# A change to a kernel

A Trainium2 kernel in raw Bass. Each change is traced through the code before it is run; then its result is given, and at the end why.

## The inputs

From the reference program:

~~~python
D_MODEL = 1024
BATCH = 1
SEQ = 2048
DEPTH = 1
DEC_BATCH = 8
DEC_SEQ = 4
PAST_LEN = 4096
PAGE_SIZE = 128
HEAD_DIM = 64
W_ATTN = D_MODEL // 2
N_HEADS_A = W_ATTN // HEAD_DIM
W_RG = D_MODEL - W_ATTN
N_RG_BLOCKS = 8
RG_BLOCK = W_RG // N_RG_BLOCKS
CONV_WIDTH = 4
RG_C = 8.0
Q_BLOCK = 128
N_GROUPS = 4
EXPERTS_PER_GROUP = 8
N_EXPERTS = N_GROUPS * EXPERTS_PER_GROUP
TOP_K = 2
D_EXPERT = D_MODEL // 2
EXPERT_BLOCK = 128
RMS_EPS = 1e-6
D_IN = 3 * W_ATTN + 2 * W_RG
SB_BIAS_NEAR = -2.0
SB_BIAS_FAR = -9.0
kernel_name = 'hymba_stickbreak_rglru_hmoe_step'
~~~

The reference program's inputs, by name, type and shape:

~~~text
x_prompt: float32 [1, 2048, 1024]
x_sample: float32 [8, 4, 1024]
cache_k: float32 [1, 320, 128, 8, 64]
cache_v: float32 [1, 320, 128, 8, 64]
state_conv: float32 [1, 8, 3, 512]
state_h: float32 [1, 8, 512]
page_table: int32 [8, 32]
c_prompt: float32 [1, 1024]
c_sample: float32 [8, 1024]
w_ada: float32 [1, 1024, 6144]
b_ada: float32 [1, 6144]
norm_mix: float32 [1, 1024]
norm_ffn: float32 [1, 1024]
w_in: float32 [1, 1024, 2560]
sb_bias: float32 [1, 8]
norm_attn: float32 [1, 8, 64]
conv_w: float32 [1, 4, 512]
conv_b: float32 [1, 512]
rg_wa: float32 [1, 8, 64, 64]
rg_ba: float32 [1, 512]
rg_wx: float32 [1, 8, 64, 64]
rg_bx: float32 [1, 512]
rg_lambda: float32 [1, 512]
norm_rg: float32 [1, 512]
w_out: float32 [1, 1024, 1024]
w_group: float32 [1, 1024, 4]
b_group: float32 [1, 4]
w_router: float32 [1, 1024, 32]
b_router: float32 [1, 32]
w1: float32 [1, 32, 1024, 512]
w3: float32 [1, 32, 1024, 512]
w2: float32 [1, 32, 512, 1024]
final_norm: float32 [1024]
~~~

## The kernel

This version passes the check below. Parts that the changes do not touch are left out, as marked.

~~~python
import math
from contextlib import ExitStack
import numpy as np
import concourse.bass as bass
from concourse import mybir
F32 = mybir.dt.float32
BF16 = mybir.dt.bfloat16
I32 = mybir.dt.int32
U32 = mybir.dt.uint32
ALU = mybir.AluOpType
ACT = mybir.ActivationFunctionType
AX_X = mybir.AxisListType.X
P = 128
D = 1024
KC = D // P
SEQ = 2048
BS, TS = 8, 4
NS = BS * TS
NTOK = SEQ + NS
PAST, PAGE = 4096, 128
NPAGES = PAST // PAGE
NPHYS = 320
H, DH = 8, 64
WA = H * DH
WR = D - WA
FC = WR // P
CONV = 4
RGC = 8.0
NG, EPG = 4, 8
# ... lines 30 to 38 stand in the diff
Y_PIECE = 204
Y_ROWS = NE * Y_PIECE
EPS = 1e-6
GRP = 512
# ... lines 43 to 56 left out
WCOL = {"q": 0, "k": WA, "v": 2 * WA, "xr": 3 * WA, "yb": 3 * WA + WR}
def ds(start, size):
    return bass.ds(start, size)
class Kit:
    def __init__(self, nc, stack, clears=True):
        self.nc, self.stack, self.sems = nc, stack, []
        if clears:
            stack.callback(self.clear)
    def sb(self, name, shape, dt=F32):
        return self.stack.enter_context(self.nc.sbuf_tensor(name, shape, dt))
    def ps(self, name, shape, dt=F32):
        return self.stack.enter_context(self.nc.psum_tensor(name, shape, dt))
    def sem(self, name):
        self.sems.append(self.nc.alloc_semaphore(name=name))
        return self.sems[-1]
    def clear(self):
# ... lines 73 to 78 stand in the diff
def modulation_phase(nc, io, keep, sems):
    with ExitStack() as stack:
        k = Kit(nc, stack)
        vec_rows = k.sb("vec_rows", [NVEC, P])
# ... lines 83 to 97 left out
        s_vec, s_c, s_st, s_small, s_bias, s_x = (k.sem(f"p1_{n}") for n in ("vec", "c", "st", "small", "bias", "x"))
        s_xs, s_sqs, s_rss, s_xns, s_xTs = (k.sem(f"p1_{n}") for n in ("xs", "sqs", "rss", "xns", "xTs"))
        s_slab = [k.sem(f"p1_slab{c}") for c in range(KC)]
        s_id, s_csig, s_cs, s_pt, s_ct, s_mm, s_rows, s_turn, s_el, s_sq, s_rs = (
            k.sem(f"p1_{n}") for n in ("id", "csig", "cs", "pt", "ct", "mm", "rows", "turn", "el", "sq", "rs"))
        ident, ones, cT = keep["ident"], keep["ones"], keep["cT"]
# ... lines 104 to 107 left out
        with nc.Block() as block:
            @block.sync
            def _(sp):
# ... lines 111 to 116 left out
                for part in ("xr", "yb", "q"):
                    at = slice(WCOL[part], WCOL[part] + 512)
                    sp.dma_start(keep["w_in"][:, :, at], w_in_d[:, :, at]).then_inc(sems[f"w_{part}"], 16)
            @block.gpsimd
            def _(pool):
                pool.memset(ident[:, :], 0.0)
# ... lines 123 to 126 left out
                pool.affine_select(out=ident[:, :], in_=ident[:, :], compare_op=ALU.not_equal, fill=1.0,
# ... lines 128 to 130 left out
                for n, name in enumerate(("rg_wa", "rg_wx")):
                    w = io[name][0].rearrange("(f two) c d -> two c f d", two=2)
                    for half in range(2):
                        at = slice(64 * half, 64 * half + 64)
                        pool.dma_start(keep["w_gate"][at, n, :, at], w[half]).then_inc(s_small, 16)
                pool.wait_ge(s_small, 64)
            @block.scalar
            def _(act):
                for name, (row, rows) in VEC_ROWS.items():
                    src = io[name][0]
                    if name in ("conv_w", "norm_attn"):
                        src = src.rearrange("j n -> (j n)")
                    act.dma_start(vec_rows[row:row + rows, :], src[0:rows * P].rearrange("(a p) -> a p", p=P)).then_inc(s_vec, 16)
# ... lines 144 to 147 left out
                act.activation(c_sig[:, :], c_rows[:, :], ACT.Sigmoid).then_inc(s_csig, 1)
# ... lines 149 to 167 left out
                act.activation(x_s[:, :], x_s[:, :], ACT.Copy, scale=ssq_s[:, 1:2]).then_inc(s_xns, 1)
            @block.tensor
            def _(pe):
# ... lines 171 to 176 left out
                pe.transpose(ps_t[:, 0:NVEC], vec_rows[:, :], ident[0:NVEC, 0:NVEC]).then_inc(s_pt, 1)
# ... lines 178 to 207 left out
                dve.tensor_copy(keep["h0"][:, :, :], ps_s[:, 96:128].rearrange("p (f n) -> p f n", f=FC))
# ... lines 209 to 268 left out
def projection_phase(nc, io, keep, sems):
    with ExitStack() as stack:
        k = Kit(nc, stack)
        x_t, ssq, rstd = keep["x_t"], keep["ssq"], keep["rstd"]
        xnT, xr, xc, ra, ig, yb = (keep[n] for n in ("xnT", "xr", "xc", "ra", "ig", "yb"))
# ... lines 274 to 289 left out
        ident, ones, vecT, modT, w_in = (keep[n] for n in ("ident", "ones", "vecT", "modT", "w_in"))
# ... lines 291 to 303 left out
        def at(name, g):
            return bank[(g * NJ + JOB[name]) % 8]
        rows = lambda name: io[name][0, 0].rearrange("(g j p) h d -> g p j (h d)", j=TPG, p=P)
        cols = lambda ap: ap.rearrange("(f p) (g t) -> g p f t", p=P, t=GRP)
        qT_d, kT_d, rgT_d = cols(io["qT_d"]), cols(io["kT_d"]), cols(io["rgT_d"])
        v_d, k_d = rows("v_prompt"), rows("k_prompt")
        with nc.Block() as block:
            @block.sync
            def _(sp):
# ... lines 313 to 315 left out
                def slabs(first, last):
                    for i in range(first, last):
                        at = 2 * D + 2 * D * (i // KC)
                        sp.dma_start(keep["slabs"][i], w_ada[i % KC, :, at:at + 2 * D]).then_inc(sems[f"slab{i}"], 16)
                for part in ("v", "k"):
                    at = slice(WCOL[part], WCOL[part] + 512)
# ... lines 322 to 531 left out
def sample_projection_phase(nc, io, keep, sems):
    with ExitStack() as stack:
# ... lines 534 to 537 left out
        xc, ra, ig, yb, gt, th, hs = (k.sb(f"{n}_s", [P, FC, NS]) for n in ("xc", "ra", "ig", "yb", "gt", "th", "hs"))
# ... lines 539 to 555 left out
        ident, ones, vecT, modT, w_in, cT = (keep[n] for n in ("ident", "ones", "vecT", "modT", "w_in", "cT"))
# ... lines 557 to 564 left out
        with nc.Block() as block:
            @block.sync
            def _(sp):
                for i in range(EARLY, 2 * KC):
                    if i >= EARLY + LOCAL:
                        sp.wait_ge(s["free"], i - EARLY - LOCAL + 1)
                    at = 2 * D + 2 * D * (i // KC)
                    sp.dma_start(slab[i], w_ada[i % KC, :, at:at + 2 * D]).then_inc(s_slab[i], 16)
                for group in range(2):
                    sp.wait_ge(s["mrow"], group + 1)
                    for b in range(4):
                        at = 2 * D * group + 512 * b
                        sp.dma_start(io["mod_d"][:, at:at + 512], mod_rows[32 * b:32 * b + 1 + BS, group, :]).then_inc(s["st"], 16)
                sp.wait_ge(s["lrow"], 2)
                sp.dma_start(io["conv_sample"][0].rearrange("b j n -> (b j) n"), conv_row[0:BS * (CONV - 1), :]).then_inc(s["st"], 16)
                sp.dma_start(io["conv_prompt"][0, 0], conv_row[BS * (CONV - 1):NCONV, :]).then_inc(s["st"], 16)
                sp.dma_start(io["h_sample"][0], h_row[0:BS, :]).then_inc(s["st"], 16)
                sp.dma_start(io["h_prompt"][0], h_row[BS:BS + 1, :]).then_inc(s["st"], 16)
                sp.wait_ge(s["st"], 192)
            @block.gpsimd
            def _(pool):
                b_ada = io["b_ada"]
                for group in range(2):
                    for b in range(4):
                        at = 2 * D + 2 * D * group + 512 * b
                        pool.dma_start(b_rows[32 * b:32 * b + 32, group, :], b_ada[:, at:at + 512].to_broadcast([32, 512])).then_inc(s["bias"], 16)
                pool.wait_ge(s["row"], 2)
# ... lines 592 to 595 left out
            def _(act):
                act.wait_ge(s["gp"], 1)
                act.activation(gt[:, :, :], gt[:, :, :], ACT.Sigmoid, scale=GELU_OUT).then_inc(s["sig"], 1)
                act.wait_ge(s["gate"], 1)
                for f in range(FC):
                    act.activation(ra[:, f, :], ps["g"][:, f * NS:f * NS + NS], ACT.Sigmoid, bias=vcol("rg_ba", f))
                    at = (FC + f) * NS
# ... lines 603 to 613 left out
                act.activation(v_row[:, :], ps["pv"][0:NS, :], ACT.Copy).then_inc(s["row"], 1)
# ... lines 615 to 619 left out
            def _(pe):
# ... lines 621 to 640 left out
                for n in range(2):
                    for f in range(FC):
                        at = (n * FC + f) * NS
# ... lines 644 to 650 left out
                pe.wait_ge(s["row"], 2)
# ... lines 652 to 660 left out
            def _(dve):
# ... lines 662 to 666 left out
                dve.nop().then_inc(s["row"], 1)
# ... lines 668 to 670 left out
                dve.tensor_copy(yb[:, :, :], part("yb"))
# ... lines 672 to 686 left out
                dve.tensor_tensor(gt[:, :, :], gt[:, :, :], yb[:, :, :], ALU.mult).then_inc(s["gp"], 1)
# ... lines 688 to 713 left out
                for t in range(TS):
                    before = keep["h0"][:, :, :] if t == 0 else h4[:, :, :, t - 1]
# ... lines 716 to 724 left out
                dve.tensor_tensor(hs[:, :, :], hs[:, :, :], yb[:, :, :], ALU.mult).then_inc(s["rg"], 1)
# ... lines 726 to 736 left out
def attention_phase(nc, io, keep, sems):
    PAIRS, TPAIRS, PPI = H // 2, NT // 2, 20
    ITEMS = [(pair, tp, c) for pair in range(PAIRS) for tp in range(TPAIRS) for c in range(tp // 2, -1, -1)]
    M = len(ITEMS)
    N = 4 * M
    PPC = 4
    CH = PPC * PAGE
    NY = PAST // CH
# ... lines 745 to 749 left out
    for n in range(TICKS):
        unit, p = place(n)
        if 2 <= n < N + 2:
            EVENTS.append((("turn", n - 2), "dve" if (n - 2) % 4 == 0 else "act"))
# ... lines 754 to 761 left out
        if p == 16 and unit in (0, NY):
            EVENTS.append((("new_scores", unit // NY), "act"))
        if p == 17 and 0 <= unit < NU:
            EVENTS.append((("scores", unit), "act"))
# ... lines 766 to 772 stand in the diff
        mask, identb = k.sb("mask", [P, P], BF16), k.sb("identb", [P, P], BF16)
        zeros = k.sb("zeros", [P, D // 2])
        take = [k.sb(f"take{i}", [P, GRP]) for i in range(4)]
        leave = [k.sb(f"leave{i}", [P, GRP]) for i in range(4)]
# ... lines 777 to 779 left out
        kp = [keep["w_out"][:, 0, PPC * i:PPC * i + PPC, :] for i in range(2)]
        vp = [keep["w_out"][:, 1, PPC * i:PPC * i + PPC, :] for i in range(2)]
# ... lines 782 to 792 left out
        o_row, o_sq = k.sb("o_row", [P, DH]), k.sb("o_sq", [P, DH])
        ssq = k.sb("s_ssq", [P, 2])
        zb = [k.ps(f"zb{i}", [P, GRP]) for i in range(3)]
        tb = [k.ps(f"tb{i}", [P, GRP]) for i in range(3)]
        ob = k.ps("ob", [P, 2, 2 * P])
        sob = k.ps("s_ob", [P, WA])
        s_set, s_z, s_lv, s_tk, s_in, s_sc, s_w, s_t, s_cd, s_ca, s_pv, s_o, s_fill = (
            k.sem(f"p4_{n}") for n in ("set", "z", "lv", "tk", "in", "sc", "w", "t", "cd", "ca", "pv", "o", "fill"))
        s_kq0, s_kq = k.sem("p4_kq_first"), [k.sem(f"p4_kq{i}") for i in range(2)]
        s_v = [k.sem(f"p4_v{i}") for i in range(2)]
        s_pg, s_small, s_vn, s_band, s_nb, s_sw, s_nw, s_spv, s_nv, s_so, s_os, s_rs, s_on = (
            k.sem(f"p5_{n}") for n in ("pg", "small", "vn", "band", "nb", "sw", "nw", "spv", "nv", "so", "os", "rs", "on"))
        s_kp = [k.sem(f"p5_k{i}") for i in range(2)]
        s_vp = [k.sem(f"p5_v{i}") for i in range(2)]
        ident, oT = keep["ident"], keep["oT"]
        cache = {name: io[name][0].rearrange("n p h d -> n p (h d)") for name in ("cache_k", "cache_v")}
        def item(n):
            pair, tp, c = ITEMS[n // 4]
            tile, par = n % 4 // 2, n % 2
            t = 2 * tp + tile
            return pair, t, c, par, (P * (t % TPG + 1) if c == t // TPG else GRP)
        def turned(eng, *name):
            eng.wait_ge(s_t, EVENT[name] + 1)
# ... lines 816 to 819 left out
        def bank(*name):
            return tb[EVENT[name] % 3]
        def page(eng, which, dst, sem, u, j):
            first = (4 * (u // NY) + j) * NPAGES + (NY - 1 - u % NY) * PPC
            for i in range(PPC):
                number = eng.value_load(pages[0:1, first + i:first + i + 1], min_val=0, max_val=NPHYS - 1)
                eng.dma_start(dst[:, i, :], cache[which][ds(number, 1)].rearrange("a p n -> (a p) n")).then_inc(sem, 16)
        with nc.Block() as block:
            @block.sync
            def _(sp):
                def load(pair, start=0):
                    i, rows = pair % 2, slice(P * pair, P * pair + P)
                    if pair >= 2:
                        sp.wait_ge(s_z, 4 * PPI * (pair - 1))
                    sp.dma_start(qT[i][:, start:], io["qT_d"][rows, start:]).then_inc(s_kq[i], 16)
                    sp.dma_start(kT[i][:, start:], io["kT_d"][rows, start:]).then_inc(s_kq[i], 16)
                    if pair >= 2:
                        sp.wait_ge(s_pv, PPI * (pair - 1))
                    sp.dma_start(vv[i][:, :, :], io["v_prompt"][0, 0].rearrange("(t p) h d -> p t (h d)", p=P)[:, :, rows]).then_inc(s_v[i], 16)
                def zero_rows(piece):
                    for half in range(2):
                        sp.dma_start(io[f"xs_d{half}"][piece * CAP:piece * CAP + G, :], zeros[0:G, :]).then_inc(s_fill, 16)
# ... lines 842 to 851 left out
                for j in range(4):
                    at = slice(32 * j, 32 * j + 32)
                    sp.dma_start(gain[at, :], io["norm_attn"][0].unsqueeze(1).to_broadcast([H, TS, DH])).then_inc(s_small, 16)
                    sp.dma_start(bias[at, :], io["sb_bias"][0].unsqueeze(1).unsqueeze(2).to_broadcast([H, TS, 1])).then_inc(s_small, 16)
# ... lines 856 to 878 left out
                sp.dma_start(keep["w_out"][:, 0, :, :], w_out_d[:, :, 0:512]).then_inc(sems["w_out0"], 16)
                turned(sp, "scores", NU - 1)
                sp.dma_start(keep["rowsS"][:, :, :], io["mod_d"][1:, :].unsqueeze(1).to_broadcast([BS, TS, 4 * D])).then_inc(sems["rows"], 16)
                sp.dma_start(keep["rowsP"][:, :, :], io["mod_d"][0:1, :].to_broadcast([P, 4 * D])).then_inc(sems["rows"], 16)
                sp.wait_ge(s_spv, PPC * NU)
                sp.dma_start(keep["w_out"][:, 1, :, :], w_out_d[:, :, 512:1024]).then_inc(sems["w_out1"], 16)
                sp.wait_ge(s_fill, 48 * NE)
            @block.gpsimd
            def _(pool):
# ... lines 888 to 910 left out
                for g in range(PPC * NU):
# ... lines 912 to 914 left out
                    for j in range(4):
                        at = (4 * (u // NY) + j) * NPAGES + (NY - 1 - u % NY) * PPC + i
                        number = pool.value_load(pages[0:1, at:at + 1], min_val=0, max_val=NPHYS - 1)
                        pool.dma_start(vp[g % 2][:, j, :], cache["cache_v"][ds(number, 1)].rearrange("a p n -> (a p) n")).then_inc(s_vp[g % 2], 16)
            @block.scalar
            def _(act):
                def turn(n):
                    _, t, c, par, cols = item(n)
                    m = n // 4
                    turned(act, "turn", n)
                    if m >= 2:
                        act.wait_ge(s_pv, m - 1)
                    act.activation(wT[m % 2][par][:, 0:cols // P, t % 2, :], bank("turn", n)[:, 0:cols].rearrange("p (j q) -> p j q", q=P),
                                   ACT.Copy).then_inc(s_ca, 1)
                def k_turn(u, p):
# ... lines 930 to 932 left out
                    act.activation(kTs[p // FC][:, p % FC, :], bank("k_turn", u, p)[:, :], ACT.Copy).then_inc(s_ca, 1)
                def w_turn(u):
# ... lines 935 to 937 left out
                    act.activation(s_wT[:, :, :], bank("w_turn", u)[:, :].rearrange("p (i q) -> p i q", i=PPC), ACT.Copy).then_inc(s_ca, 1)
                def scores(u):
# ... lines 940 to 944 left out
                    act.activation(s_take[:, :], z[:, :], ACT.Sigmoid, scale=SCALE, bias=bias[:, 0:1]).then_inc(s_ca, 1)
                def new_scores(hb):
# ... lines 947 to 953 left out
                    act.activation(take_n[:, :], z[:, 0:TS], ACT.Sigmoid, scale=SCALE, bias=bias[:, 0:1]).then_inc(s_ca, 1)
# ... lines 955 to 959 left out
                def outputs(m):
                    pair, tp, c = ITEMS[m]
                    if c == 0:
                        act.wait_ge(s_pv, m + 1)
                        act.activation(oT[:, pair, 2 * P * tp:2 * P * tp + 2 * P], ob[:, (pair * TPAIRS + tp) % 2, :], ACT.Copy).then_inc(s_o, 1)
                for n in range(TICKS + 1):
# ... lines 966 to 980 left out
                    if n < N:
                        pair, _, _, par, cols = item(n)
# ... lines 983 to 994 left out
            def _(dve):
                def first(n):
                    _, t, c, _, cols = item(n)
# ... lines 998 to 1003 left out
                def weights(n):
                    cols = item(n)[4]
# ... lines 1006 to 1008 left out
                def turn(n):
                    _, t, c, par, cols = item(n)
                    m = n // 4
                    turned(dve, "turn", n)
                    if m >= 2:
                        dve.wait_ge(s_pv, m - 1)
                    dve.tensor_copy(wT[m % 2][par][:, 0:cols // P, t % 2, :],
                                    bank("turn", n)[:, 0:cols].rearrange("p (j q) -> p j q", q=P)).then_inc(s_cd, 1)
# ... lines 1017 to 1058 left out
                def out(hb):
                    turned(dve, "out", hb)
                    src = bank("out", hb)[0:DH, 0:P].rearrange("d (j f two q) -> d two f j q", j=4, f=FC, two=2)
                    for par in range(2):
                        dst = keep["oT_new"][64 * par:64 * par + 64, :, :].rearrange("d f (b t) -> d f b t", b=BS)
                        last = dve.tensor_copy(dst[:, :, 4 * hb:4 * hb + 4, :], src[:, par])
                    last.then_inc(s_cd, 1)
                dve.memset(left_n[:, TS:], 1.0)
                first(0)
                for n in range(TICKS + 1):
# ... lines 1069 to 1087 left out
                    if n < N:
                        _, t, c, _, cols = item(n)
# ... lines 1090 to 1104 left out
            def _(pe):
# ... lines 1106 to 1111 left out
                def scores(m, tile):
                    pair, tp, c = ITEMS[m]
                    t = 2 * tp + tile
                    diagonal = c == tp // 2
                    cols = item(4 * m + 2 * tile)[4]
                    if m == 0 and tile == 0:
                        pe.wait_ge(s_kq0, 32)
                    elif (m == 2 if pair == 0 else m % PPI == 0) and tile == 0:
                        pe.wait_ge(s_kq[pair % 2], 32 * (pair // 2) + 32)
# ... lines 1121 to 1129 left out
                    if diagonal:
                        for par in range(2):
                            pe.matmul(zb[(n + par) % 3][:, cols - P:cols], identb[:, :], mask[:, :], start=False, stop=True).then_inc(s_z, 1)
                def turn(n):
                    cols = item(n)[4]
                    pe.wait_ge(s_w, n + 1)
                    to = free("turn", n)
                    for j in range(cols // P):
                        mm = pe.transpose(to[:, j * P:j * P + P], take[n % 4][:, j * P:j * P + P], ident[:, :])
                    mm.then_inc(s_t, 1)
                def values(m, half):
                    pair, tp, c = ITEMS[m]
# ... lines 1142 to 1144 left out
                    chunks = range(2 * half, min(2 * half + 2, cols1 // P))
                    if not chunks:
                        return
                    if half == 0:
                        if firsts:
                            if m:
                                pe.wait_ge(s_o, pair * TPAIRS + tp)
                            if tp == 0:
                                pe.wait_ge(s_v[pair % 2], 16 * (pair // 2) + 16)
# ... lines 1154 to 1207 left out
                def new_turn(hb):
                    pe.wait_ge(s_nw, hb + 1)
                    pe.transpose(free("new_turn", hb)[0:4 * TS, 0:P], wide_n[:, :, :].rearrange("p j t -> p (j t)"), ident[:, :]).then_inc(s_t, 1)
# ... lines 1211 to 1216 left out
                def out(hb):
                    pe.wait_ge(s_on, hb + 1)
                    pe.transpose(free("out", hb)[0:DH, 0:P], o_row[:, :], ident[:, :]).then_inc(s_t, 1)
# ... lines 1220 to 1244 left out
def router(nc, io, keep, sems, k):
    w_out = keep["w_out"]
    w_r = k.sb("w_r", [P, KC, RW])
    b_r = k.sb("b_r", [P, RW])
    o_sq, o_rs = k.sb("o_sq6", [P, FC, P]), k.sb("o_rs6", [P, FC, P])
# ... lines 1250 to 1254 left out
    t1, xT = mid[:, 2 * D:3 * D], mid[:, 3 * D:].rearrange("p (c n) -> p c n", c=KC)
    xn, nf_row = [high[:, D * i:D * i + D] for i in range(3)], high[:, 3 * D:]
    keep["o_sq"], keep["o_rs"] = o_sq, o_rs
# ... lines 1258 to 1273 left out
    hots = keep["rowsP"][:, 0:2, :].rearrange("p c n -> p (c n)")[:, 0:2 * NTL * NE].rearrange("p (t e) -> p t e", e=NE)
    adj = k.sb("adj", [P, 2 * NTL])
    ex4, sexp, e1, den = (k.sb(n, s) for n, s in (("ex4", [P, NTL, NG]), ("sexp", [P, NTL]), ("e1", [P, NTL]), ("den", [P, NTL])))
    tb, lb, cb = (keep["banks"][b] for b in (0, 1, 2))
    pb, xb = ([keep["banks"][b] for b in pair] for pair in ((3, 4), (5, 6)))
    s = {n: k.sem(f"p6_{n}") for n in (
        "wr", "small", "set", "cons",
        "oh", "or", "oT", "fe", "hd", "mm0", "mm1", "ev0", "ev1", "x1", "xs", "xn", "xT", "xe",
        "lg", "lc", "both", "cb", "dst", "gd", "ge")}
    sems["pre"] = k.sem("p6_pre")
    sems["placed"] = k.sem("p6_placed")
    sems["go"] = k.sem("p6_go")
    s_x, s_rg, s_st = ([k.sem(f"p6_{n}_{i}") for i in range(2)] for n in ("x", "rg", "st"))
    s_sc = [k.sem(f"p6_sc_{i}") for i in range(3)]
    ident, oT = keep["ident"], keep["oT"]
    gates = keep["gates"]
    rows = {P: keep["rowsP"], NS: keep["rowsS"]}
# ... lines 1291 to 1295 left out
    def sync(sp):
# ... lines 1297 to 1306 left out
        sp.dma_start(w_r[:, :, 0:NG], io["w_group"][0].rearrange("(c p) n -> p c n", p=P)).then_inc(s["wr"], 16)
        sp.dma_start(w_r[:, :, 8:RW], io["w_router"][0].rearrange("(c p) n -> p c n", p=P)).then_inc(s["wr"], 16)
        sp.dma_start(b_r[:, 0:NG], io["b_group"].to_broadcast([P, NG])).then_inc(s["small"], 16)
        sp.dma_start(b_r[:, 8:RW], io["b_router"].to_broadcast([P, NE])).then_inc(s["small"], 16)
# ... lines 1311 to 1317 stand in the diff
            if i + 2 < NTL:
                load_x(i + 2)
            if i >= 1 and i + 2 < NTL:
# ... lines 1321 to 1324 left out
    def gpsimd(pool):
# ... lines 1326 to 1337 left out
        for half in range(2):
# ... lines 1339 to 1343 left out
        def scatter(i):
# ... lines 1345 to 1347 left out
            for j in range(2):
                for half in range(2):
                    pool.indirect_dma_start(out=io[f"xs_d{half}"], out_offset=bass.IndirectOffsetOnAxis(ap=dest_u[0:n, i, j:j + 1], axis=0),
                                            in_=xn[i % 3][0:n, half * 512:half * 512 + 512], in_offset=None).then_inc(s_sc[i % 3], 16)
# ... lines 1352 to 1358 stand in the diff
        def heads_squared(i):
            t = i - 1
            if t > 0:
                act.wait_ge(s["oT"], t)
            act.activation(o_sq[:, :, :], oT[:, :, t * P:t * P + P], ACT.Square, scale=1.0 / math.sqrt(DH)).then_inc(s["oh"], 1)
        def heads_rooted(i):
            act.wait_ge(s["oT"], i)
            if i > 1:
                act.wait_ge(s["fe"], i - 1)
            act.activation(o_rs[:, :, :], tb[:, :].rearrange("p (f n) -> p f n", f=FC), ACT.Sqrt, bias=keep["eps"][:, 0:1]).then_inc(s["or"], 1)
# ... lines 1369 to 1374 left out
        def rows_turned(i):
            n = size[i]
            act.wait_ge(s["xT"], i + 1)
            if i > 0:
                act.wait_ge(s["lg"], i)
            for h in range(2):
                last = act.activation(xT[:, 4 * h:4 * h + 4, 0:n], xb[h][:, 0:4 * n].rearrange("p (c n) -> p c n", c=4), ACT.Copy)
            last.then_inc(s["xe"], 1)
# ... lines 1383 to 1395 left out
    def tensor(pe):
        def heads_summed(i):
# ... lines 1398 to 1401 left out
            pe.matmul(tb[:, :], heads[:, :], o_sq[:, :, :].rearrange("p f n -> p (f n)"), start=True, stop=True).then_inc(s["oT"], 1)
        def out_product(i, half):
# ... lines 1404 to 1408 left out
            else:
                pe.wait_ge(sems[f"w_out{half}"], 16)
# ... lines 1411 to 1419 left out
        def turn_rows(i):
            n = size[i]
            pe.wait_ge(s["xn"], i + 1)
            if i > 0:
                pe.wait_ge(s["xe"], i)
            for c in range(KC):
                mm = pe.transpose(xb[c // 4][:, (c % 4) * n:(c % 4) * n + n], xn[i % 3][0:n, c * P:c * P + P], ident[0:n, 0:n])
            mm.then_inc(s["xT"], 1)
        def logits(i):
            n = size[i]
            pe.wait_ge(s["xe"], i + 1)
# ... lines 1431 to 1458 left out
    def vector(dve):
# ... lines 1460 to 1471 left out
        def residual(i, half):
            n = size[i]
            cols = slice(half * 512, half * 512 + 512)
            dve.wait_ge(s[f"mm{half}"], i + 1)
            dve.tensor_tensor(t1[0:n, cols], pb[half][0:n, :], rows[n][0:n, R_GATE1, cols], ALU.mult).then_inc(s[f"ev{half}"], 1)
# ... lines 1477 to 1571 left out
        dve.tensor_scalar(place[:, :], cnt[:, :], 1.0 / G, float(G - 1) / G - 0.5 + 1.0 / (2 * G), ALU.mult, ALU.add)
# ... lines 1573 to 1580 left out
        dve.scalar_tensor_tensor(out=off[:, :], in0=place[:, :], scalar=-float(G), in1=cnt[:, :], op0=ALU.mult, op1=ALU.add)
        dve.tensor_tensor_scan(pick[:, :], ones_row[:, :], place[:, :], den[:, 0:1], ALU.mult, ALU.add)
        dve.drain()
        dve.tensor_scalar(off[:, :], off[:, :], float(G), None, ALU.add)
# ... lines 1585 to 1587 left out
        dve.tensor_scalar(pick[:, :], pick[:, :], float(G), 4.0 * G, ALU.mult, ALU.add)
# ... lines 1589 to 1614 left out
    def emptied(sp, which):
        if which == "oT":
            sp.wait_ge(s["fe"], NT)
        elif which == "w_out":
# ... lines 1619 to 1625 left out
        else:
            for b in range(3):
                sp.wait_ge(s_sc[b], 64 * len(range(b, NTL, 3)))
    return sync, gpsimd, scalar, tensor, vector, emptied
# ... lines 1630 to 1650 stand in the diff
        count = eng.alloc_register(f"blocks_{eng.engine.name}")
        eng.reg_mov(count, 0)
        for e in range(NE):
            blocks = blocks_of(eng, e)
            extra = before(e) if before else None
            with eng.Fori(0, blocks) as b:
                body(eng.snap(count, min_val=0, max_val=MAX_BLOCKS), e, b, extra)
                eng.reg_add(count, count, 1)
        return eng.snap(count, min_val=NE, max_val=MAX_BLOCKS)
    def sync(sp):
# ... lines 1661 to 1669 stand in the diff
                emptied(sp, "oT")
            if e == 2:
# ... lines 1672 to 1687 stand in the diff
        sp.dma_start(keep["x1_a"], x1_rows[:, 0:8, :]).then_inc(sems["x1_a"], 16)
        sp.dma_start(keep["x1_b"], x1_rows[:, 8:12, :]).then_inc(sems["x1_b"], 16)
        sp.reg_add(done, done, blocks_of(sp, NE - 2))
        hold(sp, s["y"], sp.snap(done, min_val=1, max_val=MAX_BLOCKS), s["sp"])
        sp.dma_start(keep["x1_c"], x1_rows[:, 12:16, :]).then_inc(sems["x1_c"], 16)
# ... lines 1693 to 1708 stand in the diff
            load(n, pool.snap(e * CAP + offs + b * G))
            store(n)
        n = experts(pool, body, before)
# ... lines 1712 to 1798 stand in the diff
    with ExitStack() as stack:
        k = Kit(nc, stack)
        keep["banks"] = [k.ps(f"bank7_{b}", [P, 512]) for b in range(7)]
        keep["y"] = k.sb("y7", [P, 2, XW])
        sems["st"] = k.sem("p7_st")
# ... lines 1804 to 1826 left out
def final_phase(nc, io, keep, sems):
    SETS, YS = 4, 6
    with ExitStack() as stack:
# ... lines 1830 to 1838 left out
        s = {n: k.sem(f"p8_{n}") for n in ("f", "dg", "mm", "x2", "sq", "out")}
        s_y = [k.sem(f"p8_y{i}") for i in range(YS)]
        s_st = [k.sem(f"p8_st{i}") for i in range(SETS)]
        rows = {P: keep["rowsP"], NS: keep["rowsS"]}
# ... lines 1843 to 1846 left out
        with nc.Block() as block:
# ... lines 1848 to 1889 left out
            def _(pe):
                for i in range(NTL):
# ... lines 1892 to 1896 left out
                    for half in range(2):
                        cols = slice(512 * half, 512 * half + 512)
# ... lines 1899 to 1925 left out
def build_program(nc, io):
    with ExitStack() as stack:
        k = Kit(nc, stack, clears=False)
        keep = {
            "ident": k.sb("ident", [P, P]), "ones": k.sb("ones", [P, P]), "eps": k.sb("eps", [P, 1]),
# ... lines 1931 to 1936 left out
        sems = {f"w_{part}": k.sem(f"w_{part}") for part in WCOL}
        with ExitStack() as inner:
# ... lines 1939 to 1942 left out
            for name in ("xc", "ra", "ig", "yb"):
                keep[name] = ki.sb(name, [P, FC, GRP])
            flat = lambda t: t[:, :, :].rearrange("p a n -> p (a n)")
            keep["slabs"] = ([keep["x_t"][:, 2 * i:2 * i + 2, :].rearrange("p a n -> p (a n)") for i in range(2)] +
                             [flat(keep["xr"])[:, 0:4 * 512]] + [flat(keep[name]) for name in ("xc", "ra", "ig", "yb")] +
                             [keep["xnT"][:, 4 * i:4 * i + 4, :].rearrange("p a n -> p (a n)") for i in range(2)])
            for i in range(len(keep["slabs"])):
                sems[f"slab{i}"] = ki.sem(f"early_slab{i}")
# ... lines 1951 to 1953 left out
            keep["conv0"], keep["h0"] = ki.sb("conv0", [P, FC, BS * (CONV - 1)]), ki.sb("h0", [P, FC, BS])
# ... lines 1955 to 1959 left out
        keep["offs"] = k.sb("offs", [1, NE], I32)
        keep["ydest_u"] = k.sb("ydest_u", [P, NTL, 2], U32)
        keep["gates"] = k.sb("gates", [P, 2, NTL])
# ... lines 1963 to 1978 stand in the diff
        router_experts_phase(nc, io, keep, sems)
        final_phase(nc, io, keep, sems)
SCRATCH = {"qT_d": ((WA, SEQ), F32), "kT_d": ((WA, SEQ), F32), "rgT_d": ((WR, SEQ), F32),
           "x1_d": ((NTOK, D), F32), "mod_d": ((1 + BS, 4 * D), F32), "xs_d0": ((NE * CAP, D // 2), F32), "xs_d1": ((NE * CAP, D // 2), F32),
           "ys_d": ((Y_ROWS, D), F32)}
INPUTS = ["x_prompt", "x_sample", "cache_k", "cache_v", "state_conv", "state_h", "page_table", "c_prompt", "c_sample",
          "w_ada", "b_ada", "norm_mix", "norm_ffn", "w_in", "sb_bias", "norm_attn", "conv_w", "conv_b", "rg_wa", "rg_ba",
          "rg_wx", "rg_bx", "rg_lambda", "norm_rg", "w_out", "w_group", "b_group", "w_router", "b_router", "w1", "w3",
          "w2", "final_norm"]
# ... lines 1988 to 1996 left out
    arrays, io = {}, {}
# ... lines 1998 to 2000 left out
        io[name] = nc.dram_tensor(f"in_{name}", a.shape, _mybir.dt.from_np(a.dtype), kind="ExternalInput").ap()
    for name, shape in OUTPUTS.items():
        io[name] = nc.dram_tensor(f"out_{name}", shape, _mybir.dt.float32, kind="ExternalOutput").ap()
    for name, (shape, dt) in SCRATCH.items():
        io[name] = nc.dram_tensor(name, shape, dt, kind="Internal").ap()
# ... lines 2006 to 2008 left out
~~~

## The check

Each version is built for the chip and then run in the instruction-level simulator with its race detector on. The run must end, and the outputs must be finite and agree with the reference within bounds. A version can fail by a data race, a semaphore race, a deadlock, NaN or inf, wrong values, a read of memory that it has not written, or a refusal by the build. The simulator fills memory that was never written with NaN and refuses most reads of bytes that still belong to an earlier tile.

## Change 1, to the kernel above

~~~diff
--- before.py
+++ after.py
@@ -30,9 +30,11 @@
 NE = NG * EPG
 DE = D // 2
 EC = DE // P
-STRIPS = 2
-G = P // STRIPS
-XW = D // STRIPS
+G = 64
+STRIPS = 4
+Q = P // STRIPS
+UNITS = G // Q
+XW = UNITS * (D // STRIPS)
 RW = 8 + NE
 CAP = G + -(-NTOK // G) * G
 MAX_BLOCKS = 2 * NTOK // G + 1 + NE
@@ -73,6 +75,8 @@
         if self.sems:
             self.nc.clear_and_free_semaphores(self.sems)
             self.nc.all_engine_barrier()
+def in_strips(d, row, u):
+    return d[ds(row + u * Q, Q), :].rearrange("b (s n) -> s b n", n=D // STRIPS)
 def hold(eng, sem, value, passed):
     eng.wait_ge(sem, value)
     eng.sem_inc(passed, 1)
@@ -766,7 +770,7 @@
     EVENT = {name: e for e, (name, _) in enumerate(EVENTS)}
     with ExitStack() as stack:
         k = Kit(nc, stack)
-        shared = keep["w13_0"][:, :, :, :].rearrange("p c a n -> p (c a n)")
+        shared = keep["w13_0"][:, :, :, :].rearrange("p a c n -> p (a c n)")
         kT = [shared[:, SEQ * i:SEQ * i + SEQ] for i in range(2)]
         qT = [shared[:, SEQ * (2 + i):SEQ * (2 + i) + SEQ] for i in range(2)]
         vv = [k.sb(f"vv{i}", [P, NT, P]) for i in range(2)]
@@ -1311,7 +1315,7 @@
         load_x(1)
         load_rg(2)
         for at, name in enumerate(("w1", "w3")):
-            sp.dma_start(keep["w13_0"][:, :, at, :], io[name][0, 0].rearrange("(c p) n -> p c n", p=P)).then_inc(sems["pre"], 16)
+            sp.dma_start(keep["w13_0"][:, at, :, :], io[name][0, 0].rearrange("(p c) n -> p c n", p=P)).then_inc(sems["pre"], 16)
         for i in range(NTL):
             sp.wait_ge(s["x1"], i + 1)
             sp.dma_start(io["x1_d"][row0[i]:row0[i] + size[i], :], x1[i % 2][0:size[i], :]).then_inc(s_st[i % 2], 16)
@@ -1352,7 +1356,8 @@
         for i in range(NTL):
             scatter(i)
         pool.wait_ge(sems["go"], 1)
-        pool.dma_start(io["ys_d"][0:G, :].rearrange("r (s n) -> s r n", n=XW), keep["y"][:, 0, :]).then_inc(sems["st"], 16)
+        for u in range(UNITS):
+            pool.dma_start(in_strips(io["ys_d"], 0, u), keep["y"][:, 0, 0:D // STRIPS]).then_inc(sems["st"], 16)
         for b in range(3):
             pool.wait_ge(s_sc[b], 64 * len(range(b, NTL, 3)))
     def scalar(act):
@@ -1630,21 +1635,18 @@
 def experts_of(nc, io, keep, sems, k, emptied):
     SLOTS = 3
     w13, w2 = [keep[f"w13_{i}"] for i in range(SLOTS)], [keep[f"w2_{i}"] for i in range(SLOTS)]
-    x_in, xT = keep["o_rs"][:, :, :].rearrange("p c n -> p (c n)"), keep["o_sq"]
-    x_turn = keep["rowsP"][:, 2, 0:XW]
-    sg, hid = k.sb("sg7", [P, 2, P]), k.sb("hid", [P, 2, P])
-    hT = k.sb("hT", [P, 2, P])
+    x_in = keep["rowsP"][:, 2, :].rearrange("p (a n) -> p a n", a=2)
+    x_turn = keep["o_rs"][:, :, :].rearrange("p c n -> p (c n)")
+    xT = keep["o_sq"][:, :, :].rearrange("p c n -> p (c n)").rearrange("p (c u b) -> p c u b", c=KC, u=UNITS)
+    sg, hid = k.sb("sg7", [P, UNITS, P]), k.sb("hid", [P, UNITS, P])
+    hT = k.sb("hT", [P, UNITS, EC, Q])
     y = keep["y"]
-    xb, yb = keep["banks"][5], keep["banks"][3]
-    h, tb = ([keep["banks"][b] for b in pair] for pair in ((4, 6), (0, 1)))
-    s = {n: k.sem(f"p7_{n}") for n in ("in", "cp", "xT", "xe", "h", "sg", "hid", "hT", "he", "y", "ye", "sp")}
+    yb, h = keep["banks"][3], [keep["banks"][b] for b in (4, 6)]
+    s = {n: k.sem(f"p7_{n}") for n in ("in", "cp", "xT", "h0", "h1", "sg", "hT", "y", "ye", "sp")}
     s["st"] = sems["st"]
     s_w13 = [k.sem(f"p7_w13{i}") for i in range(SLOTS)]
     s_w2 = [k.sem(f"p7_w2{i}") for i in range(SLOTS)]
-    ident = keep["ident"]
     src = {n: io[n][0] for n in ("w1", "w3", "w2")}
-    def strips(d, row):
-        return d[ds(row, G), :].rearrange("r (s n) -> s r n", n=XW)
     def blocks_of(eng, e):
         return eng.value_load(keep["n_blocks"][0:1, e:e + 1], min_val=1, max_val=CAP // G - 1)
     def experts(eng, body, before=None):
@@ -1661,9 +1663,9 @@
         done = sp.alloc_register("blocks_done")
         sp.reg_mov(done, 0)
         emptied(sp, "low")
-        sp.dma_start(w2[0][:, :, :], src["w2"][0].rearrange("(c p) n -> p c n", p=P)).then_inc(s_w2[0], 16)
+        sp.dma_start(w2[0][:, :, :], src["w2"][0].rearrange("(p j) n -> p j n", p=P)).then_inc(s_w2[0], 16)
         sp.wait_ge(sems["placed"], 1)
-        sp.wait_ge(s["in"], 32)
+        sp.wait_ge(s["in"], 64)
         for e in range(NE):
             i = e % SLOTS
             if e == 1:
@@ -1672,16 +1674,19 @@
                 emptied(sp, "w_out")
             if e >= SLOTS:
                 sp.reg_add(done, done, blocks_of(sp, e - SLOTS))
-                hold(sp, s["y"], sp.snap(done, min_val=1, max_val=MAX_BLOCKS), s["sp"])
+                freed = sp.snap(done, min_val=1, max_val=MAX_BLOCKS)
+                hold(sp, s["h1"], freed, s["sp"])
             if e > 0:
                 for at, name in enumerate(("w1", "w3")):
-                    sp.dma_start(w13[i][:, :, at, :], src[name][e].rearrange("(c p) n -> p c n", p=P)).then_inc(s_w13[i], 16)
+                    sp.dma_start(w13[i][:, at, :, :], src[name][e].rearrange("(p c) n -> p c n", p=P)).then_inc(s_w13[i], 16)
             if e == 1:
                 emptied(sp, "mid")
             if e == 2:
                 emptied(sp, "high")
+            if e >= SLOTS:
+                hold(sp, s["y"], freed, s["sp"])
             if e > 0:
-                sp.dma_start(w2[i][:, :, :], src["w2"][e].rearrange("(c p) n -> p c n", p=P)).then_inc(s_w2[i], 16)
+                sp.dma_start(w2[i][:, :, :], src["w2"][e].rearrange("(p j) n -> p j n", p=P)).then_inc(s_w2[i], 16)
         x1_rows = io["x1_d"][0:SEQ, :].rearrange("(t p) n -> p t n", p=P)
         sp.reg_add(done, done, blocks_of(sp, NE - 3))
         hold(sp, s["y"], sp.snap(done, min_val=1, max_val=MAX_BLOCKS), s["sp"])
@@ -1693,16 +1698,21 @@
         sp.dma_start(keep["x1_s"], io["x1_d"][SEQ:, :]).then_inc(sems["x1_s"], 16)
     def gpsimd(pool):
         pool.nop().then_inc(s["ye"], 2)
-        pool.nop().then_inc(s["cp"], 1)
+        pool.nop().then_inc(s["cp"], 2)
         pool.wait_ge(sems["placed"], 1)
         def load(n, row):
             hold(pool, s["cp"], n + 1, s["sp"])
-            for half in range(2):
-                pool.dma_start(x_in[64 * half:64 * half + 64, :], strips(io[f"xs_d{half}"], row)).then_inc(s["in"], 16)
+            for u in range(UNITS):
+                for half in range(2):
+                    pool.dma_start(x_in[64 * half:64 * half + 64, ds(n & 1, 1), u * (XW // 2):(u + 1) * (XW // 2)].rearrange("p a n -> p (a n)"),
+                                   in_strips(io[f"xs_d{half}"], row, u)).then_inc(s["in"], 16)
+            hold(pool, s["in"], 64 * n + 64, s["sp"])
         def store(n):
             hold(pool, s["ye"], n + 1, s["sp"])
-            hold(pool, s["st"], 16 * n + 16, s["sp"])
-            pool.dma_start(strips(io["ys_d"], n * G + G), y[:, ds(n & 1, 1), :].rearrange("p a n -> p (a n)")).then_inc(s["st"], 16)
+            hold(pool, s["st"], 32 * n + 32, s["sp"])
+            for u in range(UNITS):
+                pool.dma_start(in_strips(io["ys_d"], n * G + G, u),
+                               y[:, ds(n & 1, 1), u * (XW // 2):(u + 1) * (XW // 2)].rearrange("p a n -> p (a n)")).then_inc(s["st"], 16)
         def before(e):
             return pool.value_load(keep["offs"][0:1, e:e + 1], min_val=0, max_val=G)
         def body(n, e, b, offs):
@@ -1712,87 +1722,74 @@
         load(n, 0)
         store(n)
         store(n + 1)
-        hold(pool, s["st"], 16 * n + 48, s["sp"])
-        hold(pool, s["in"], 32 * n + 32, s["sp"])
+        hold(pool, s["st"], 32 * n + 96, s["sp"])
     def scalar(act):
         def landed(n):
-            act.wait_ge(s["in"], 32 * n + 32)
-            act.activation(x_turn[:, :], x_in[:, :], ACT.Copy).then_inc(s["cp"], 1)
-        def turned(n):
-            act.wait_ge(s["xT"], n + 1)
-            act.activation(xT[:, :, :], xb[:, :].rearrange("p (c n) -> p c n", n=P), ACT.Copy).then_inc(s["xe"], 1)
+            act.wait_ge(s["in"], 64 * n + 64)
+            act.wait_ge(s["xT"], 2 * n + 1)
+            act.activation(x_turn[:, :].rearrange("p (u c a) -> p u c a", u=UNITS, c=KC),
+                           x_in[:, ds(n & 1, 1), :].rearrange("p z (u a c) -> p (z u) c a", u=UNITS, c=KC), ACT.Copy).then_inc(s["cp"], 1)
+        def gated(n, u):
+            act.wait_ge(s[f"h{u}"], n + 1)
+            act.activation(sg[:, u, :], h[u][:, 0:P], ACT.Sigmoid).then_inc(s["sg"], 1)
+        def result(n):
+            act.wait_ge(s["st"], 32 * n + 64)
+            act.wait_ge(s["y"], n + 1)
+            act.activation(y[:, ds(n & 1, 1), :].rearrange("p a n -> p (a n)"), yb[:, :], ACT.Copy).then_inc(s["ye"], 1)
         def body(n, e, b, extra):
             landed(n + 1)
-            for half in range(2):
-                act.wait_ge(s["h"], 2 * n + half + 1)
-                act.activation(sg[:, half, :], h[half][:, 0:P], ACT.Sigmoid).then_inc(s["sg"], 1)
-            turned(n + 1)
+            for u in range(UNITS):
+                gated(n, u)
+            result(n)
+        act.nop().then_inc(s["xT"], 1)
         act.wait_ge(sems["placed"], 1)
         landed(0)
-        turned(0)
         experts(act, body)
     def tensor(pe):
-        def turn(n):
-            pe.wait_ge(s["cp"], n + 2)
-            for c in range(XW // P):
-                mm = pe.transpose(xb[:, c * P:c * P + P], x_turn[:, c * P:c * P + P], ident[:, :])
-            mm.then_inc(s["xT"], 1)
-        def hidden(i, half, chunks):
-            for c in chunks:
+        def hidden(i, u):
+            for c in range(KC):
                 for q in range(STRIPS):
-                    cols = slice(q * (DE // STRIPS) + half * P, q * (DE // STRIPS) + half * P + P)
-                    mm = pe.matmul(h[half][q * G:q * G + G, 0:2 * P], xT[:, c % (XW // P), c // (XW // P) * G:c // (XW // P) * G + G],
-                                   w13[i][:, c, :, cols], start=(c == 0), stop=(c == KC - 1))
+                    mm = pe.matmul(h[u][q * Q:q * Q + Q, 0:2 * P], xT[:, c, u, :], w13[i][:, :, c, q * P:q * P + P], start=(c == 0), stop=(c == KC - 1))
             return mm
-        def turn_hidden(n, half):
-            pe.wait_ge(s["hid"], 2 * n + half + 1)
-            pe.transpose(tb[half][:, 0:P], hid[:, half, :], ident[:, :]).then_inc(s["hT"], 1)
-        def out(i, n, half):
-            pe.wait_ge(s["he"], 2 * n + half + 1)
-            for q in range(STRIPS):
-                for p in range(STRIPS):
-                    mm = pe.matmul(yb[p * G:p * G + G, :], hT[:, half, q * G:q * G + G], w2[i][:, q * (EC // STRIPS) + half, p * XW:p * XW + XW],
-                                   start=(half == 0 and q == 0), stop=(half == 1 and q == STRIPS - 1))
+        def out(i, u):
+            for j in range(EC):
+                for q in range(STRIPS):
+                    mm = pe.matmul(yb[q * Q:q * Q + Q, u * (XW // 2):(u + 1) * (XW // 2)], hT[:, u, j, :], w2[i][:, j, q * (XW // 2):(q + 1) * (XW // 2)],
+                                   start=(j == 0), stop=(j == EC - 1))
             return mm
         def body(n, e, b, extra):
             i = e % SLOTS
-            pe.wait_ge(s["xe"], n + 1)
-            hidden(i, 0, range(KC)).then_inc(s["h"], 1)
-            hidden(i, 1, range(5))
-            turn_hidden(n, 0)
-            hidden(i, 1, range(5, KC)).then_inc(s["h"], 1)
-            out(i, n, 0)
-            turn_hidden(n, 1)
-            turn(n + 1)
-            out(i, n, 1).then_inc(s["y"], 1)
+            for u in range(UNITS):
+                pe.wait_ge(s["xT"], 2 * n + u + 2)
+                hidden(i, u).then_inc(s[f"h{u}"], 1)
+            pe.wait_ge(s_w2[i], 16 * (e // SLOTS) + 16)
+            for u in range(UNITS):
+                pe.wait_ge(s["hT"], 2 * n + u + 1)
+                mm = out(i, u)
+            mm.then_inc(s["y"], 1)
         def before(e):
             i = e % SLOTS
             if e == 0:
                 pe.wait_ge(sems["pre"], 32)
             else:
                 pe.wait_ge(s_w13[i], 32 * (e // SLOTS + (1 if i else 0)))
-            pe.wait_ge(s_w2[i], 16 * (e // SLOTS) + 16)
         pe.wait_ge(sems["placed"], 1)
-        turn(0)
         experts(pe, body, before)
     def vector(dve):
+        def turn_rows(n, u):
+            dve.wait_ge(s["cp"], n + 3)
+            dve.transpose(xT[:, :, u, :], x_turn[:, u * (XW // 2):(u + 1) * (XW // 2)]).then_inc(s["xT"], 1)
         def body(n, e, b, extra):
-            def silu(half):
-                dve.wait_ge(s["sg"], 2 * n + half + 1)
-                dve.tensor_tensor(sg[:, half, :], sg[:, half, :], h[half][:, 0:P], ALU.mult)
-                dve.drain()
-                dve.tensor_tensor(hid[:, half, :], sg[:, half, :], h[half][:, P:2 * P], ALU.mult).then_inc(s["hid"], 1)
-            def turned(half):
-                dve.wait_ge(s["hT"], 2 * n + half + 1)
-                dve.tensor_copy(hT[:, half, :], tb[half][:, 0:P]).then_inc(s["he"], 1)
-            silu(0)
-            turned(0)
-            silu(1)
-            turned(1)
-            dve.wait_ge(s["st"], 16 * n + 32)
-            dve.wait_ge(s["y"], n + 1)
-            dve.tensor_copy(y[:, ds(n & 1, 1), :].rearrange("p a n -> p (a n)"), yb[:, :])
-            dve.drain().then_inc(s["ye"], 1)
+            for u in range(UNITS):
+                dve.wait_ge(s["sg"], 2 * n + u + 1)
+                dve.tensor_tensor(sg[:, u, :], sg[:, u, :], h[u][:, 0:P], ALU.mult)
+                dve.drain()
+                dve.tensor_tensor(hid[:, u, :], sg[:, u, :], h[u][:, P:2 * P], ALU.mult)
+                dve.drain()
+                dve.transpose(hT[:, u, :, :].rearrange("p j b -> p (j b)"), hid[:, u, :].rearrange("p (a j) -> p j a", j=EC)).then_inc(s["hT"], 1)
+                turn_rows(n + 1, u)
+        for u in range(UNITS):
+            turn_rows(0, u)
         experts(dve, body)
     return sync, gpsimd, scalar, tensor, vector
 def router_experts_phase(nc, io, keep, sems):
@@ -1963,16 +1960,16 @@
         keep["rowsP"] = k.sb("rowsP", [P, 4, D])
         rows_s = k.sb("rowsS", [P, 4, D])
         keep["rowsS"], keep["rows_mem"] = rows_s[0:NS, :, :], (keep["rowsP"], rows_s)
-        keep["w13_0"] = k.sb("w13_0", [P, KC, 2, DE])
+        keep["w13_0"] = k.sb("w13_0", [P, 2, KC, DE])
         keep["oT"], keep["w_out"] = k.sb("oT", [P, FC, SEQ]), k.sb("w_out", [P, 2, KC, 512])
         for name in ("w_out0", "w_out1", "rows", "x1_a", "x1_b", "x1_c", "x1_s"):
             sems[name] = k.sem(name)
         attention_phase(nc, io, keep, sems)
         for i in range(3):
             keep[f"w2_{i}"] = k.sb(f"w2_{i}", [P, EC, D])
-        keep["w13_1"] = keep["oT"][:, :, :].rearrange("p f n -> p (f n)").rearrange("p (c a n) -> p c a n", c=KC, a=2)
-        keep["w13_2"] = keep["w_out"][:, :, :, :].rearrange("p h c n -> p (h c n)").rearrange("p (c a n) -> p c a n", c=KC, a=2)
-        tiles = lambda t: t[:, :, :, :].rearrange("p c a n -> p c (a n)")
+        keep["w13_1"] = keep["oT"][:, :, :].rearrange("p f n -> p (f n)").rearrange("p (a c n) -> p a c n", c=KC, a=2)
+        keep["w13_2"] = keep["w_out"][:, :, :, :]
+        tiles = lambda t: t[:, :, :, :].rearrange("p a c n -> p (a c n)").rearrange("p (t d) -> p t d", d=D)
         keep["x1_a"], keep["x1_b"] = tiles(keep["w13_2"]), keep["w2_2"][:, :, :]
         keep["x1_c"], keep["x1_s"] = tiles(keep["w13_0"])[:, 0:4, :], tiles(keep["w13_0"])[0:NS, 4, :]
         keep["yy"] = tiles(keep["w13_1"])
~~~

### Trace

1. Hunks in order.
 - Constants: G=64 and XW=2*256=512 keep their values. STRIPS goes from 2 to 4; Q=32 and UNITS=2 are new.
 - `in_strips`: DRAM view of 32 rows in strips of 256 columns.
 - `shared`, `w13_0`: reshaped to [P, 2, KC, DE].
 - Weights: loaded as `(p c)`, w2 as `(p j)`.
 - Router's initial ys_d store: now two DMAs on `st`.
 - Experts: `x_in` moves to rowsP row 2 (two slots), `x_turn` to o_rs, `xT` stays in o_sq as [P, 8, 2, 32]. Banks 3, 4 and 6 are used; 0, 1 and 5 dropped. Semaphores xe, h, hid, he go; h0, h1 come.
 - SP frees w13 by h1 and w2 by y. Pool's counts double.
 - ACT evacuates y. DVE transposes replace PE ones.
 - `w13_1`, `w13_2`, `tiles`: reshaped.

2. Feature order into the first matmul. Partition 64*half+32*s+b of `x_in` holds strip z=2*half+s, token 32u+b, feature 256z+n. `landed` writes `x_turn[p,u,c,a]` from n=8a+c. The Trainium skill's VectorE page says the DVE transpose makes independent 32×32 blocks, so `xT[32z+a,c,u,b]` holds feature 256z+8a+c = 8(32z+a)+c. The weight view `"(p c) n -> p c n"` puts feature 8p+c at partition p, chunk c. They agree with p=32z+a.

3. Second matmul. `h[u][32q+b, 0:128]` is hidden feature 128q+n for w1; columns 128:256 are w3, from rhs [128,2,128]. The transpose input `"p (a j) -> p j a"` gives `hT[32q+a,u,j,b]` = feature 128q+4a+j = 4(32q+a)+j. The w2 view `(p j)` has 4p+j. `yb[32q+b, 256u+n]` is token 32u+b, column 256q+n; `in_strips(ys_d, ...)` makes partition 32s+b with column 256s+n. Values close.

4. PSUM flags. Does `start=(c == 0)` for q=1 wipe q=0? Per the skill's PSUM page, a zero region is bank × 32-partition quadrant, and each q writes its own quadrant. In `out`, u=1 restarts the same bank and quadrant as u=0. Only bits are cleared, u=0's group has finished its four j, and its columns are not written again. Closed.

5. Store counts. The initial two DMAs give st=32. `store(0)` waits 32, `store(n)` waits 32n+32, and after it st=32n+64. ye starts at 2, so `store(n)` waiting n+1 needs results 0..n-2: it stores block n-2 from slot n&1. `result(n)` overwrites that slot after st ≥ 32n+64, which is `store(n)` complete. The tail does stores N and N+1, ending at 32+32(N+2)=32N+96, the final hold. Exact.

6. Load counts. Four DMAs of 16 make 64 per load, and `hold(pool, s["in"], 64 * n + 64, ...)` ends each load, so only one load's DMAs share the semaphore at a time. cp=2+landings; `load(n)` waits n+1, so landings 0..n-2 are done and slot n&1 is free. The removed tail wait on `in` is covered by the hold inside `load(N,0)`. Row bound: 64+32*64=2112, plus 32 and 32 gives 2176=CAP.

7. xT counts. The ACT nop adds 1, each `turn_rows` adds 1. `landed(n)` waits 2n+1: all turns of n-1 done, so `x_turn` is free. PE waits 2n+u+2: value after `turn_rows(n,u)` is 1+2n+u+1. DVE waits cp ≥ n+3, the value after `landed(n)`. For n=0, u=0: cp 3, xT 2. For n=50, u=1: cp 53, xT 103. Could another increment meet the wait for 1? DVE's first turn needs `landed(0)`, which follows the nop; and `landed(0)` needs pool's load, which follows pool's nop on cp. Both pairs are ordered.

8. Overwrites within the expert loop.
 - `xT` u: `turn_rows(n+1,u)` follows DVE's wait on sg ≥ 2n+u+1, hence `h{u}` ≥ n+1, hence `hidden(n,u)` complete.
 - `h[u]`: `hidden(n+1,u)` waits xT=2n+u+4, signalled after DVE's two reads of `h[u]` in block n.
 - `sg`: `gated(n+1,u)` waits that hidden, so the same chain.
 - `hT`: DVE's unit u of n+1 waits sg from ACT, issued after `result(n)`, which waited y ≥ n+1, so `out(n)` is done.

9. Suspicion: does anything keep `out(n+1,0)` off `yb` while ACT still reads it, now that DVE no longer copies it? PE waits hT ≥ 2n+3, which follows sg ≥ 2n+3, signalled by `gated(n+1,0)` behind `result(n)` on ACT. The skill calls ACT's queue strict FIFO, but that alone is issue order. The passing `rows_turned` signals two activations through `last.then_inc(s["xe"], 1)` and PE reads both results, so completion follows order under this checker. The chain holds on that footing; it is the access with least slack.

10. DVE read-after-write. The skill warns that a DVE op reading its predecessor's result needs more than order. Drains stand between sg, hid and the transpose; `turn_rows` has its cp wait. Closed.

11. Deadlock. ACT body n begins with `landed(n+1)`, needing load n+1. Pool reaches it after `store(n)`, which needs result n-2, already past. `landed(n+1)` needs xT 2n+3 from `turn_rows(n,1)`, issued in DVE body n-1 or its prologue. DVE unit 0's turn needs cp n+4 from that landing, before `gated`. PE's w2 wait now runs in each block; each expert has at least one block. The last landing N is fed by `load(n, 0)`. No cycle.

12. Weight slots. At e=3, `freed` is the blocks of expert 0; h1 reaching it means every hidden of expert 0 read `w13_0`, h0 included as PE completes in order. w2 waits y. Final loads hold y. `tiles` gives 8192/1024=8 rows of D, so x1_a, x1_c and x1_s fit.

13. Moved buffers. `x_turn` (o_rs) is written by ACT after `placed`, where pool's DMA wrote before. `xT` (o_sq) is written by DVE after cp 3, itself after `placed`. `x_in` takes all 1024 columns of rowsP row 2, where the old code used 512. Whether a router tile sits in columns 512:1024 past `placed` lies in left-out lines; the printed `hots` is in rows 0:2. Row 2 as modulation is already dead, since its first half was overwritten.

14. Legality. Output starts 0/32/64/96 match the column tiles. ACT's operands have three free dims [2,8,32]. Transposes are SBUF to SBUF; one side is 2-D and the other 3-D, with 256 or 128 elements each. `y[:, ds(n & 1, 1), 256u:...]` folds a size-1 dim whose step 512 differs from 256; a size-1 dim has no step to respect. Whether the builder accepts these forms is not printed. No wait is left on the dropped semaphores in the printed lines.

15. Weighing. Layout, counts, reuse and liveness all close. The riskiest access is PE's rewrite of `yb` against ACT's `result`, closed by `gated(n+1,0)` behind it and its sg signal. What remains is the builder's acceptance of the transpose and size-1 views, and unseen tenants of rowsP row 2. The forecast is that the version passes.

Verdict before the run: it passes the check (chance of passing: 75 in 100).

### Result

The version passed the check. It also gave the right result on a Trainium2 chip.

## Why change 1 passed

A near version failed with a semaphore race:

~~~text
SemaphoreRace: SP (I-21649) waits for semaphore $159 p7_in >= 64, which can be met by Pool (I-22559) (incremented it to 16), Pool (I-22566) (incremented it to 32), Pool (I-22579) (incremented it to 48), Pool (I-22586) (incremented it to 64) and also by Pool (I-22579) (incremented it to 48), Pool (I-22586) (incremented it to 64), Pool (I-22559) (incremented it to 80), Pool (I-22566) (incremented it to 96): on hardware the wait may pass after either.
~~~

From that version to this one:

~~~diff
--- before.py
+++ after.py
@@ -1707,4 +1707,5 @@
                     pool.dma_start(x_in[64 * half:64 * half + 64, ds(n & 1, 1), u * (XW // 2):(u + 1) * (XW // 2)].rearrange("p a n -> p (a n)"),
                                    in_strips(io[f"xs_d{half}"], row, u)).then_inc(s["in"], 16)
+            hold(pool, s["in"], 64 * n + 64, s["sp"])
         def store(n):
             hold(pool, s["ye"], n + 1, s["sp"])
@@ -1723,5 +1724,4 @@
         store(n + 1)
         hold(pool, s["st"], 32 * n + 96, s["sp"])
-        hold(pool, s["in"], 64 * n + 64, s["sp"])
     def scalar(act):
         def landed(n):
~~~

The most breakable place is the `in` semaphore once `x_in` has two slots. `pool.nop().then_inc(s["cp"], 2)` lets `load(1)`, which waits for `cp` ≥ 2, start before any landing. Loads 0 and 1 could then be in flight together on `in`, with four DMAs of 16 each. Before the change `cp` began at 1, so `load(1)` needed landing 0, which itself had waited for `in`.

The line that restores order is `hold(pool, s["in"], 64 * n + 64, s["sp"])` at the end of `load`: Pool issues nothing of load n+1 until load n has counted in full. The near version had that hold only once, after the last stores.

Its message shows the result. SP's `sp.wait_ge(s["in"], 64)` could be met by I-22559, I-22566, I-22579 and I-22586 at 16 to 64, or by a set in which I-22559 and I-22566 recur at 80 and 96. Those two ids recurring are likely the next trip of the block loop, that is load 1's first two DMAs.

The deciding rule is in the message and in the Trainium skill's DMA page: two DMAs in flight on one semaphore can fill each other's count, so a threshold short of their total does not show which one landed. ACT's wait in `landed` has the same form; the message does not name it.

The trace in hindsight. The forecast was right. Step 6 decided it: the hold "ends each load, so only one load's DMAs share the semaphore at a time"; it did not name SP's own wait for 64, the one the near version's message reports.

Steps 9, 13 and 14 left doubts. Step 9 took ACT's completion order from `rows_turned`, a guess the race detector accepted. Step 13 rested partly on left-out lines for other tenants of `rowsP` row 2, and step 14 on the builder taking the transposes and the size-1 views. The passing run settles both for this version; the correct chip result is separate evidence for the values.

To carry over. When a change adds a second buffer slot and raises the starting credit, check whether DMAs of two loads can now be in flight on one completion semaphore, and find the wait that ends one load before the next is issued.
